# A change to a kernel

A Trainium2 kernel in raw Bass. Each change is traced through the code before it is run; then its result is given, and at the end why.

## The inputs

From the reference program:

~~~python
D_MODEL = 1024
BATCH = 1
SEQ = 512
DEPTH = 2
GRID_W = 64
CTX_LEN = 256
CONV_W = 1024
CONV_K = 3
N_HEADS = 8
N_KV_HEADS = 2
HEAD_DIM = 128
GROUP = N_HEADS // N_KV_HEADS
Q_BLOCK = 128
ROPE_THETA = 10000.0
ROPE_AXIS_DIM = HEAD_DIM // 2
ROPE_PAIRS = ROPE_AXIS_DIM // 2
ATTN_SCALE = HEAD_DIM ** -0.5
GLA_HEADS = 4
GLA_DK = D_MODEL // 2
GLA_DV = D_MODEL
GLA_DKH = GLA_DK // GLA_HEADS
GLA_DVH = GLA_DV // GLA_HEADS
GLA_RANK = 16
GLA_TAU = 16.0
GLA_CHUNK = 64
N_BRANCH = 3
EPS = 1e-6
IN_SPLITS = (CONV_W, CONV_W, CONV_W, CONV_W,
             N_HEADS * HEAD_DIM, N_KV_HEADS * HEAD_DIM, N_KV_HEADS * HEAD_DIM,
             N_HEADS * HEAD_DIM,
             GLA_DK, GLA_DK, GLA_DV, GLA_RANK, GLA_RANK, GLA_DV,
             N_BRANCH * D_MODEL)
IN_WIDTH = sum(IN_SPLITS)
DEPTH_2 = 1
HEAD_DIM_2 = 64
A_HEADS = 4
A_VDIM = 2 * HEAD_DIM_2
B_HEADS = 8
B_KV_HEADS = 2
B_WINDOW = 128
C_HEADS = 8
C_KV_HEADS = 2
CMP_BLOCK = 32
CMP_STRIDE = 16
CMP_HIDDEN = 256
def setup_inputs(seed=0):
    out = dict(first_inputs(seed))
    for name, value in second_inputs(seed + 1).items():
        if name != "x":
            out[name + "_2"] = value
    return out
def setup_inputs(seed=0):
    import zlib
    import numpy as np
    out = dict(_drawn_inputs(seed))
    spreads = {}
    factors = {'g_post': 3.087,
     'q_norm_g': 8.0,
     'k_norm_g': 8.0,
     'b_decay_fwd': 8.0,
     'b_decay_bwd': 8.0,
     'gla_norm_g': 7.551,
     'b_gate': 8.0,
     'sinks_2': 50.693,
     'qk_gain_2': 3.066,
     'diff_subln_2': 4.12}
    for name, (base, spread) in spreads.items():
        noise = np.random.default_rng([zlib.crc32(name.encode()), seed]).standard_normal(out[name].shape)
        drawn = base * np.exp(spread * noise) if base else spread * noise
        out[name] = __import__('jax').numpy.asarray(drawn.astype(out[name].dtype))
    for name, factor in factors.items():
        out[name] = (out[name] * factor).astype(out[name].dtype)
    return out
~~~

## The kernel

This version passes the check below. Parts that the changes do not touch are left out, as marked.

~~~python
from contextlib import ExitStack, contextmanager
import numpy as np
import concourse.bass as bass
from concourse import mybir
F32 = mybir.dt.float32
F32R = mybir.dt.float32r
ACT = mybir.ActivationFunctionType
ALU = mybir.AluOpType
AX = mybir.AxisListType
ds = bass.ds
P = 128
D = 1024
KT = D // P
LAT, CTX = 512, 256
ALL = LAT + CTX
LT, CT = LAT // P, CTX // P
# ... lines 17 to 36 left out
AQ, AK, AV = 0, 512, 1024
# ... lines 38 to 44 left out
NB2 = 31
BUCKETS = 32
TOE = LAT + P - 1
FF = 4096
R_BADA, R_GPRE, R_GPOST, R_CONV, R_GLAG, R_BG, R_QG, R_KG, R_C = 0, 24, 32, 40, 64, 66, 90, 91, 92
# ... lines 50 to 55 left out
def phases_to(name):
    return PHASES.index(name) + 1
S_GAIN, S_SUB, S_MIX, S_MLP = 0, 8, 9, 17
S_ROWS = 25
RING = 4
# ... lines 61 to 93 left out
    return np.concatenate([np.asarray(v, np.float32) for v in c.values()], axis=1)
# ... lines 95 to 102 left out
def constants2():
    dist = LAT - 1 - np.arange(TOE)
    n = np.maximum(dist, 0)
    nf = np.maximum(n, 1).astype(np.float32)
    large = 16 + (np.log(nf / np.float32(16)) / np.float32(np.log(128 / 16)) * 16).astype(np.int32)
    bucket = np.where(n < 16, n, np.minimum(large, BUCKETS - 1))
    out = np.zeros((P, 2 * (TOE + 1) + 2 * LT * 32), np.float32)
    for w, ok in enumerate((dist >= 0, (dist >= 0) & (dist < 128))):
# ... lines 111 to 117 stand in the diff
    m[:, 1, :, :NB2] = np.where(keep, 0, NEG)
    return out
class Steps:
    def __init__(self, eng, sem):
        self.eng, self.sem, self.base, self.k = eng, sem, 0, 0
    def __call__(self, ins):
        ins.then_inc(self.sem, 1)
        self.k += 1
    def settle(self):
        self.eng.wait_ge(self.sem, self.base + self.k)
    @contextmanager
    def loop(self, i, n, per):
        start = self.base + self.k
        self.base, self.k = start + i * per, 0
        yield
        assert self.k == per, (self.k, per)
        self.base, self.k = start + n * per, 0
class Turns:
    def __init__(self, size):
        self.size, self.k, self.add = size, 0, 0
# ... lines 138 to 141 left out
    def number(self):
        return self.k + self.add * self.size
    def next(self):
        self.k += 1
# ... lines 146 to 148 left out
    def loop(self, i, n, per):
        assert per % self.size == 0, per
        start = self.k
        self.add = i * (per // self.size)
        yield
        assert self.k == start + per, (self.k - start, per)
        self.k, self.add = start + n * per, 0
N_INPUTS = 3 + 10 * DEPTH + 5
def two_blocks(nc, a, out, stop=None):
    ctx = ExitStack()
    with ctx:
        def sb(name, shape):
            return ctx.enter_context(nc.sbuf_tensor(name, shape, F32))
        def sem(name):
            return ctx.enter_context(nc.semaphore(name))
# ... lines 164 to 172 left out
        def as_part(x):
            at = x.offset
# ... lines 175 to 190 left out
        stage, zz = sb("stage", [P, ALL]), sb("zz", [P, 2, ALL])
# ... lines 192 to 215 left out
        ident, ones, blk, anti, rot = (const(n) for n in ("ident", "ones", "blk", "anti", "rot"))
# ... lines 217 to 277 left out
        cmask = con2[:, 2 * (TOE + 1):].rearrange("p (k t c) -> p k t c", k=2, t=LT)
        vA = take_con(LT, 512)
        vB, vS, vW = (take_con(LT, P) for _ in range(3))
        y2 = take(12, LAT, at=0)
        acc2 = acc
        kB, kS, kW = take(LAT, at=base), take(LAT), take(LAT)
        gates = take(LT, 24)
        kc = take(64)
        vc = take(2, 64)
        lam, sinkb = small[:, 50:54], small[:, 54:62]
        stat2 = small[:, 64:96].rearrange("p (a b) -> p a b", a=4)
        n2sq, n2ln, n2rs, n2raw = take(LAT), take(LAT), take(LAT), take(LAT)
        assert used[0] >= base + 4 * ALL
        base2 = used[0]
# ... lines 292 to 297 left out
        w1v = take(16, 256, at=base2)
        tk = take(2, LAT, at=4096)
        posrow = take(2, P)
        pos = take(2, 16)
        tpos = take(2, 2 * NB2, 16)
# ... lines 303 to 315 stand in the diff
        h3 = take(KT, LAT)
        ob = take(LT, D, at=0)
        def parts(hi, lo):
            return as_part(hi), as_part(lo)
        roundA = rounded.rearrange("p (f n) -> p f n", f=KT)
        round2 = rounded.rearrange("p (f n) -> p f n", f=12)
        hP = parts(xT[:], hT[:])
# ... lines 323 to 329 left out
        def bank(b, n=512):
            return ps[:, b * 512:b * 512 + n]
# ... lines 332 to 336 left out
        w_used = sem("w_used")
        w_rounded, w_split = sem("w_rounded"), sem("w_split")
# ... lines 339 to 343 left out
        phase, inputs_in, out_done = sem("phase"), sem("inputs_in"), sem("out_done")
# ... lines 345 to 361 left out
        zf_tanh, zz_done = sem("zf_tanh"), sem("zz_done")
        gin_landed, acc_made = [sem(f"gin_landed{s}") for s in range(4)], sem("acc_made")
        relb_ready = sem("relb_ready")
        in2, tab2_turned, rows_done, rows_kept = sem("in2"), sem("tab2_turned"), sem("rows_done"), sem("rows_kept")
        rows_mm, lam_sum, w1_in, hid_ready, hid_done = (sem(n) for n in ("rows_mm", "lam_sum", "w1_in", "hid_ready", "hid_done"))
        tk_twice = sem("tk_twice")
        hx_ready, gelu_arg, gelu_tanh = sem("hx_ready"), sem("gelu_arg"), sem("gelu_tanh")
# ... lines 369 to 390 stand in the diff
            if isinstance(j, int):
# ... lines 392 to 398 stand in the diff
            return [(0, LAT)] + ([(LAT, ALL)] if n == ALL else [])
        def gla_units(l):
            fwd = [4, 5, 0, 1, 2, 3]
            bwd = [5, 4, 3, 2, 1, 0]
# ... lines 403 to 419 left out
        GLA_FILL = [[6, 6, 6, 6], [7, 6, 6, 5]]
        GLA_PLACES = [[12, 12, 12, 12], [13, 12, 12, 12]]
        def gla_fillers(l, i):
            gates = [(2, f) for f in range(KT)] + [(0, f) for f in range(KT)]
            first = sum(GLA_FILL[l][:i]) - 2 * i
            mine = gates[first:first + GLA_FILL[l][i] - 2]
            return [(None, 2 * i), (None, 2 * i + 1)] + mine
        def fill_edges(l, i):
            steps, places = KT * GLA_FILL[l][i], GLA_PLACES[l][i]
# ... lines 429 to 442 left out
        def _(sp):
            tiles = Turns(RING)
            def load(src, kt=KT, m=P):
                if not (isinstance(tiles.number(), int) and tiles.number() < RING):
                    sp.wait_ge(w_used, tiles.number() + 1 - RING)
                v = src.rearrange("(k p) m -> p k m", p=P)
                s = tiles.slot()
                for h in (64, 0):
                    sp.dma_start(ring[h:h + 64, s, 0:kt, 0:m], v[h:h + 64]).then_inc(w_landed[s], 16)
                tiles.next()
            def rows(dst, r, src, c0=0):
# ... lines 454 to 572 left out
            sp.dma_start(sinkb, a["sinks_2"].to_broadcast([P, 8])).then_inc(in2, 16)
            keep_x(LAT, KT)
            for c in (AV + 2 * P, AV + 3 * P, BV, CKV + 3 * P, BK, CKV + 2 * P, CKV + 4 * P, CKV + 5 * P):
                load(w[:, c:c + P])
            load(w[:, CG:CG + 24], m=24)
            def load_halves(c, i):
                sp.wait_ge(w_used, tiles.number() + 1 - RING)
# ... lines 580 to 599 stand in the diff
                    for s in range(2):
                        load(w[:, ds(i * 256 + MG2 + b * D + s * P, P)])
                        src = wbr[:, ds(i * 256 + s * P, P)]
                        if b == 0:
                            load(src, 4)
                        else:
                            sp.wait_ge(w_used, tiles.number() + 1 - RING)
# ... lines 607 to 627 left out
        def _(pool):
            tiles, splits = Turns(RING), Turns(RING)
            v = nc.gpsimd
            def split(kt=KT, m=P):
                s, h = tiles.slot(), splits.slot()
                pool.wait_ge(w_landed[s], tiles.earlier() * 32 + 32)
                pool.wait_ge(w_used, tiles.number() + 1 - RING)
                raw = ring[:, s, 0:kt, 0:m]
                hi = rounded_tile(h)[:, 0:kt, 0:m]
                v.tensor_tensor(hi, raw, ones[:, 0:m].unsqueeze(1).to_broadcast([P, kt, m]), ALU.mult).then_inc(w_rounded, 1)
                pool.wait_ge(w_rounded, splits.number() + 1)
                v.tensor_tensor(ringR[:, s, 0:kt, 0:m], raw, hi.bitcast(F32), ALU.subtract).then_inc(w_split, 1)
# ... lines 640 to 670 left out
        def _(pe):
            tiles, uses, splits = Turns(RING), Turns(2), Turns(RING)
# ... lines 673 to 679 left out
            def all_read():
                for s in range(2):
                    pe.wait_ge(pair_free[s], uses.uses_of(s))
# ... lines 683 to 686 left out
            def this_tile():
                return rounded_tile(splits.slot()), ringR[:, tiles.slot()]
# ... lines 689 to 693 left out
            def product_of_parts(o, w, x, first, last):
                mm(o, w[0], x[0], first, False)
                mm(o, w[0], x[1], False, False)
                return mm(o, w[1], x[0], False, last)
# ... lines 698 to 845 left out
                    def turn(t, free):
                        pe.wait_ge(prob_done, u0 + t + 1)
                        pe.wait_ge(*free)
                        for s in range(NT if t < LT else CT):
                            x = nc.tensor.transpose(bank(4, 1024)[:, s * P:(s + 1) * P],
                                                    prob[:, t % 2, s * P:(s + 1) * P], ident)
                        x.then_inc(turned, 1)
# ... lines 853 to 1016 left out
            def block_norm_mm(c, m, n=LAT):
                pe.wait_ge(sq2_ready, c + 1)
                pe.wait_ge(rs2_ready, c)
                mm(bank(3, n), m, n2sq[:, 0:n], True, True).then_inc(ms2_done, 1)
# ... lines 1021 to 1041 left out
            for kv in range(2):
                nc.tensor.transpose(bank(6 + kv, 16), posrow[0:16, kv], ident[0:16, 0:16]).then_inc(tab2_turned, 1)
# ... lines 1044 to 1062 left out
            pe.wait_ge(hid_ready, 4)
            for g in range(2):
                for k in range(2):
                    o = k * 62 + g * NB2
                    last = mm(bank(2)[0:NB2, g * 64:(g + 1) * 64], hid[:, 1, o:o + NB2], w2v[:, k], k == 0, k == 1)
# ... lines 1068 to 1148 stand in the diff
            for b in range(3):
                with pe.Fori(0, KT // 2) as i, tiles.loop(i, KT // 2, 4), uses.loop(i, KT // 2, 4), splits.loop(i, KT // 2, 4):
                    for s in range(2):
                        turned_tile(hP, LAT)
                        pe.wait_ge(part_lo, parts_made[0])
# ... lines 1154 to 1162 left out
            with pe.Fori(0, 4) as i, tiles.loop(i, 4, 8), uses.loop(i, 4, 2):
                for _ in range(2):
                    pe.wait_ge(pair_free[uses.slot()], uses.earlier())
                    for f in range(4):
# ... lines 1167 to 1170 left out
                        last.then_inc(w_used, 1)
# ... lines 1172 to 1184 left out
        def _(act):
# ... lines 1186 to 1188 left out
            def do(o, i, f, **kw):
                return nc.scalar.activation(o, i, f, **kw)
            def phase_end(name):
                act.drain().then_inc(phase, 1)
                ends[0] += 3
                act.wait_ge(phase, ends[0])
                return name == stop
            def product():
                act.wait_ge(w_used, tiles.number() + 1)
                return uses.slot()
            def release(ins):
                ins.then_inc(pair_free[uses.slot()], 1)
                skip()
            def skip(n=1):
                for _ in range(n):
                    tiles.next()
                    uses.next()
# ... lines 1206 to 1208 left out
            def inverse_root(dst, lnbuf, src, count, sem_read=None):
                ins = do(lnbuf, src, ACT.Ln, scale=1.0 / count, bias=eps)
                if sem_read is None:
                    own(ins)
                    own.settle()
                else:
                    ins.then_inc(sem_read[0], 1)
                    act.wait_ge(*sem_read)
                return do(dst, lnbuf, ACT.Exp, scale=-0.5)
# ... lines 1218 to 1316 left out
                    def exp(t):
                        w = ALL if t < LT else CTX
                        act.wait_ge(max_done, u0 + t + 1)
                        do(bank(6, w), bank(6, w), ACT.Exp, scale=HD ** -0.5, bias=stat[:, t % 2, 1:2],
                           accum_out=stat[:, t % 2, 2:3]).then_inc(exp_done, 1)
# ... lines 1322 to 1463 left out
            def square2(c, src, n=LAT):
                act.wait_ge(ms2_done, c)
                do(n2sq[:, 0:n], src, ACT.Square).then_inc(sq2_ready, 1)
            def root2(c, count, n=LAT):
                act.wait_ge(ms2_done, c + 1)
                act.wait_ge(n2_ready, c)
                inverse_root(n2rs[:, 0:n], n2ln[:, 0:n], bank(3, n), count).then_inc(rs2_ready, 1)
# ... lines 1471 to 1473 left out
            def keep(c, src):
                act.wait_ge(n2_ready, c)
                return do(n2raw, src, ACT.Copy)
            def normed2(c):
                p = product()
                square2(c, bank(2 * p))
                release(keep(c, bank(2 * p)))
                root2(c, 64)
# ... lines 1482 to 1503 left out
            for kv in range(2):
                act.wait_ge(hid_done, kv + 1)
                do(hx[:, 2 * kv, 0:124], bank(6 - 2 * kv, 124), ACT.Copy).then_inc(hx_ready, 1)
                act.wait_ge(gelu_arg, kv + 1)
                do(hx[:, 2 * kv + 1, 0:124], hx[:, 2 * kv + 1, 0:124], ACT.Tanh, scale=GELU).then_inc(gelu_tanh, 1)
            act.wait_ge(hid_done, 3)
            square2(3, bank(0, 2 * NB2), 2 * NB2)
            root2(3, 64, 2 * NB2)
            act.wait_ge(hid_done, 4)
# ... lines 1513 to 1564 stand in the diff
            for b in range(3):
                with act.Fori(0, KT // 2) as i, tiles.loop(i, KT // 2, 4), uses.loop(i, KT // 2, 4):
                    for s in range(2):
                        p = product()
# ... lines 1569 to 1592 left out
            for t in range(LT):
                act.wait_ge(out_turned, t + 1)
                do(ob[:, t], pair(uses.slot(), 1024), ACT.Copy).then_inc(out_copied, 1)
# ... lines 1596 to 1598 left out
        def _(dve):
# ... lines 1600 to 1603 left out
            def phase_end(name):
                dve.drain().then_inc(phase, 1)
                ends[0] += 3
                dve.wait_ge(phase, ends[0])
                return name == stop
            def stt(o, a0, s, a1, op0, op1):
                return v.scalar_tensor_tensor(out=o, in0=a0, scalar=s, in1=a1, op0=op0, op1=op1)
            def product():
                dve.wait_ge(w_used, tiles.number() + 1)
                return uses.slot()
            def release(ins):
                ins.then_inc(pair_free[uses.slot()], 1)
                skip()
            def skip(n=1):
                for _ in range(n):
                    tiles.next()
                    uses.next()
            def all_read():
                for s in range(2):
                    dve.wait_ge(pair_free[s], uses.uses_of(s))
# ... lines 1624 to 1660 left out
            for l in range(DEPTH):
# ... lines 1662 to 1724 left out
                    def maximum(t):
                        w = ALL if t < LT else CTX
                        st = stat[:, t % 2]
                        dve.wait_ge(scores_done, u0 + t + 1)
                        own(v.reduce_max(st[:, 0:1], bank(6, w), AX.X))
                        own.settle()
                        v.tensor_scalar(st[:, 1:2], st[:, 0:1], -HD ** -0.5, None, ALU.mult).then_inc(max_done, 1)
# ... lines 1732 to 1924 left out
                for f in range(KT):
                    own(v.tensor_tensor(y[:, f, 0:n], y[:, f, 0:n], rs[:, 0:n], ALU.mult))
                    own.settle()
                    for k, (lo, hi) in enumerate(spans(n)):
                        ins = stt(xT[:, f, lo:hi], y[:, f, lo:hi], gpost[:, f, k:k + 1], xT[:, f, lo:hi], ALU.mult, ALU.add)
# ... lines 1930 to 1946 left out
            scol = par2[:, S_SUB:S_SUB + 1]
            own(v.tensor_scalar(scol, scol, 1.0 - LAM0, None, ALU.mult))
            dve.wait_ge(in2, 64)
            for k in range(2):
                own(v.tensor_tensor(lamp, lamb[:, 128 * k:128 * k + 64], lamb[:, 128 * k + 64:128 * k + 128], ALU.mult))
                own.settle()
                v.tensor_reduce(lam[:, k:k + 1], lamp, AX.X, ALU.add).then_inc(lam_sum, 1)
                dve.wait_ge(lam_sum, k + 1)
            normed_h(S_MIX, hP)
            def normed_tile(c, dst, gain):
                dve.wait_ge(rs2_ready, c + 1)
                stt(dst, n2raw, gain, n2rs, ALU.mult, ALU.mult).then_inc(n2_ready, 1)
            def gain(g):
                return par2[:, S_GAIN + g:S_GAIN + g + 1]
# ... lines 1961 to 1972 left out
            for kv in range(2):
                for g in range(2):
                    dve.wait_ge(tk_twice, 2 * kv + g + 1)
                    for r in range(2):
                        half = slice(r * 64, (r + 1) * 64)
                        src = bank(2 * kv + g)[half]
                        win = bass.AP(src.tensor, src.offset + r, [list(src.ap[0]), [16, NB2], [2, 16]])
                        ins = v.tensor_tensor(tpos[half, kv, g * NB2:(g + 1) * NB2], win,
                                              pos[half, kv].unsqueeze(1).to_broadcast([64, NB2, 16]), ALU.add)
                        if (g, r) == (1, 1):
                            ins.then_inc(hid_ready, 1)
# ... lines 1984 to 1986 left out
            for kv in range(2):
# ... lines 1988 to 1996 left out
                own(stt(u_, u_, 1.0, x_, ALU.add, ALU.mult))
                own.settle()
                v.tensor_scalar(hid[:, kv, 0:124], u_, 0.5, None, ALU.mult).then_inc(hid_ready, 1)
            dve.wait_ge(rs2_ready, 4)
# ... lines 2001 to 2077 stand in the diff
            for b in range(3):
                with dve.Fori(0, KT // 2) as i, tiles.loop(i, KT // 2, 4), uses.loop(i, KT // 2, 4), \
                        own.loop(i, KT // 2, 2):
                    for s in range(2):
                        skip()
# ... lines 2083 to 2114 left out
            with dve.Fori(0, 4) as i, tiles.loop(i, 4, 8), uses.loop(i, 4, 2):
                for s in range(2):
                    for _ in range(3):
                        tiles.next()
                    dve.wait_ge(w_used, tiles.number() + 1)
# ... lines 2120 to 2125 left out
def kernel(**inputs):
# ... lines 2127 to 2131 left out
    arrays, args = {}, {}
    given = dict(inputs, con=constants(), con2=constants2())
    for name, value in given.items():
        v = _np.ascontiguousarray(value)
        arrays[f"in_{name}"] = v
        args[name] = nc.dram_tensor(f"in_{name}", v.shape, _mybir.dt.from_np(v.dtype), kind="ExternalInput").ap()
# ... lines 2138 to 2142 left out
~~~

## The check

Each version is built for the chip and then run in the instruction-level simulator with its race detector on. The run must end, and the outputs must be finite and agree with the reference within bounds. A version can fail by a data race, a semaphore race, a deadlock, NaN or inf, wrong values, a read of memory that it has not written, or a refusal by the build. The simulator fills memory that was never written with NaN and refuses most reads of bytes that still belong to an earlier tile.

## Change 1, to the kernel above

~~~diff
--- before.py
+++ after.py
@@ -111,7 +111,7 @@
         b = np.where(ok, bucket, BUCKETS)
         out[b, w * (TOE + 1) + np.arange(TOE)] = 1
     t = np.arange(LAT)
-    keep = (np.arange(NB2)[None] * 16 + 31 <= t[:, None]).reshape(LT, P, NB2).transpose(1, 0, 2)
+    keep = (np.arange(NB2)[None] * 16 + 31 <= t[:, None]).reshape(LT, P, NB2)[:, ::-1].transpose(1, 0, 2)
     base = 2 * (TOE + 1)
     m = out[:, base:].reshape(P, 2, LT, 32)
     m[:, 0, :, :NB2] = keep
@@ -303,13 +303,14 @@
         w2k, w2v = take(2, P), take(2, 64)
         hid = take(2, 128)
         hx = take(4, 128)
-        qt_ = take(4, LAT, at=base2)
-        wb = take(5, LAT)
-        prob2 = take(4, LAT)
+        qt_ = take(2, 4, LAT, at=base2)
+        wb = take(2, 5, LAT)
+        prob2 = take(3, LAT)
+        pTcmp = take(LAT)
         assert used[0] <= more
-        vAh = take(LT, P, at=KT * ALL)
-        pT2 = take(2, LT, LAT)
-        pTcmp = take(LAT)
+        pT2 = take(3 * LT, LAT, at=KT * ALL)
+        rawA, sqA, rsA = stage[:, 0:LAT], zz[:, 0, 0:LAT], zz[:, 1, 0:LAT]
+        nsink = sb("nsink", [P, 8])[:]
         tha2, tmp2 = take(LAT, at=base2), take(LAT)
         U = take(FF // P, LAT, at=0)
         rl = take(LAT)
@@ -369,22 +370,41 @@
         bias_in, sq2_ready, ms2_done, rs2_ready = sem("bias_in"), sem("sq2_ready"), sem("ms2_done"), sem("rs2_ready")
         n2_ready, scores2, max2, exp2 = sem("n2_ready"), sem("scores2"), sem("max2"), sem("exp2")
         prob2_ready, turned2, pT2_ready, pv2 = sem("prob2_ready"), sem("turned2"), sem("pT2_ready"), sem("pv2")
+        sqA_ready, msA_done, rsA_ready, nA_ready = sem("sqA_ready"), sem("msA_done"), sem("rsA_ready"), sem("nA_ready")
+        fill_kept, gates_turned = sem("fill_kept"), sem("gates_turned")
         o2_read, relu_ready, out_turned, out_copied = sem("o2_read"), sem("relu_ready"), sem("out_turned"), sem("out_copied")
         rows_dram = nc.dram_tensor("bias_rows", [20, TOE + 1], F32).ap()
         heads2, turns2 = [], 0
-        for kind, g, subs in (("A", 0, ("c0", "c1")), ("B", 0, ("b",)), ("B", 1, ("b",)),
-                              ("C", 0, ("sel", "win", "cmp")), ("C", 1, ("sel", "win", "cmp"))):
-            for qt in range(LT):
+        for i in range(4):
+            pT_use = 7 * i
+            for kind, g, subs in (("A", 0, ("c",)), ("B", 0, ("b",)), ("B", 1, ("b",)),
+                                  ("C", 0, ("sel", "win", "cmp")), ("C", 1, ("sel", "win", "cmp"))):
                 for sub in subs:
-                    lo = max(qt - 1, 0) * P if kind == "B" else 0
-                    w = NB2 if sub == "cmp" else (qt + 1) * P - lo
-                    tn = None if sub == "c0" else turns2
-                    turns2 += tn is not None
-                    heads2.append(dict(kind=kind, g=g, qt=qt, sub=sub, lo=lo, w=w, turn=tn,
-                                       end=qt == LT - 1 and sub == subs[-1]))
-        NS2 = len(heads2)
+                    for qt in range(LT):
+                        lo = max(qt - 1, 0) * P if kind == "B" else 0
+                        w = NB2 if sub == "cmp" else (qt + 1) * P - lo
+                        for part in ("c0", "c1") if sub == "c" else (sub,):
+                            heads2.append(dict(i=i, kind=kind, g=g, qt=qt, sub=part, lo=lo, w=w, turn=turns2,
+                                               use=None if sub == "cmp" else pT_use))
+                        turns2 += 1
+                    pT_use += sub != "cmp"
+        NS2 = len(heads2) // 4
         NORM0 = 4
-        LEAD = 3
+        VALUES_AT = [("A", 0, 8, 2), ("B", 0, 17, 2), ("B", 1, 19, 2), ("C", 0, 28, 3), ("C", 1, 40, 3)]
+        PV_BEFORE = {("A", "c1"): (-1, 4), ("B", 0): (0, 0), ("B", 1): (0, 0), ("sel", 0): (0, 1), ("win", 0): (0, 2),
+                     ("sel", 1): (0, 3), ("win", 1): (0, 4), ("cmp", 0): (0, 0), ("cmp", 1): (0, 4)}
+        def values_before(u):
+            at, k = PV_BEFORE[("A", "c1") if u["kind"] == "A" else ("B", u["g"]) if u["kind"] == "B" else (u["sub"], u["g"])]
+            return max((u["i"] + at) * 5 + k, 0)
+        FILL_AT = [2, 3, 4, 5, 6, 6, 7, 7]
+        def fill_event(c, i):
+            return NORM0 + 4 * (i + 1) + c
+        def turned_round(x):
+            dims = [list(d) for d in x.ap]
+            assert dims[-1] == [1, P]
+            return bass.AP(x.tensor, x.offset + P - 1, dims[:-1] + [[-1, P]])
+        def pT_slot(use):
+            return use % 3 * LT
         def mm(o, l, r, first, last):
             return nc.tensor.matmul(o, l, r, start=first, stop=last)
         def row(buf, j, lo=0, hi=None):
@@ -392,7 +412,7 @@
                 return buf[:, j, lo:hi]
             return buf[:, ds(j, 1), lo:hi].rearrange("p a n -> p (a n)")
         def score_bank(n, w):
-            return bank((6, 7, 0, 2)[n % 4], w)
+            return bank((6, 7, 0, 3)[n % 4], w)
         def col(buf, j):
             return buf[:, j:j + 1] if isinstance(j, int) else buf[:, ds(j, 1)]
         def spans(n):
@@ -580,20 +600,22 @@
                 s = tiles.slot()
                 for g in (1, 0):
                     sp.dma_start(ring[:, s, :, g * 64:(g + 1) * 64],
-                                 w[:, ds(i * 64 + c + g * 256, 64)].rearrange("(k p) m -> p k m", p=P))\
+                                 w[:, i * 64 + c + g * 256:i * 64 + c + g * 256 + 64].rearrange("(k p) m -> p k m", p=P))\
                         .then_inc(w_landed[s], 16)
                 tiles.next()
             sp.wait_ge(rows_kept, 48)
-            with sp.Fori(0, 4) as i, tiles.loop(i, 4, 4):
-                load(w[:, ds(i * P + AQ, P)])
-                load(w[:, ds(i * P + AK, P)])
+            for i in range(4):
+                load(w[:, i * P + AQ:i * P + AQ + P])
+                load(w[:, i * P + AK:i * P + AK + P])
                 load_halves(BQ, i)
                 load_halves(CQ2, i)
-                sp.wait_ge(phase, 3 * phases_to("cmp"))
-                sp.wait_ge(scores2, i * NS2)
-                for k in (4, 3, 2, 1, 0):
-                    r = rows_dram[ds(i + 4 * k, 1), 0:LAT]
-                    sp.dma_start(wb[:, k], bass.AP(r.tensor, r.offset, [[1, P], [1, LAT]])).then_inc(bias_in, 16)
+                if i == 0:
+                    sp.wait_ge(phase, 3 * phases_to("cmp"))
+                if i > 1:
+                    sp.wait_ge(max2, (i - 1) * NS2)
+                for k in range(5):
+                    r = rows_dram[i + 4 * k:i + 4 * k + 1, 0:LAT]
+                    sp.dma_start(wb[:, i % 2, k], bass.AP(r.tensor, r.offset, [[1, P], [1, LAT]])).then_inc(bias_in, 16)
             for b in range(3):
                 wbr = a["w_branch_2"][0, b]
                 with sp.Fori(0, KT // 2) as i, tiles.loop(i, KT // 2, 4):
@@ -1068,81 +1090,108 @@
             last.then_inc(hid_done, 1)
             if phase_end("cmp"):
                 return
-            with pe.Fori(0, 4) as i, tiles.loop(i, 4, 4), uses.loop(i, 4, 4), splits.loop(i, 4, 4):
-                c0 = i * 5 + NORM0
-                s0, t0 = i * NS2, i * turns2
-                pe.wait_ge(exp2, i * NS2)
-                for c in range(4):
-                    turned_tile(hP, LAT)
-                    if c:
-                        block_norm_mm(c0 + (c - 1), blk)
-                block_norm_mm(c0 + 3, blk)
-                pe.wait_ge(n2_ready, c0 + 4)
-                pe.wait_ge(bias_in, i * 80 + 80)
-                def scores(n):
-                    u = heads2[n]
-                    b = score_bank(n, u["w"])
-                    pe.wait_ge(exp2, s0 + max(n - 3, 0))
-                    g, q0 = u["g"] * 64, u["qt"] * P
-                    if u["kind"] == "A":
-                        g = 64 * (u["sub"] == "c1")
-                        q, k = qt_[g:g + 64, 0, q0:q0 + P], qt_[g:g + 64, 1]
-                    elif u["kind"] == "B":
-                        q, k = qt_[g:g + 64, 2, q0:q0 + P], kB[g:g + 64]
-                    else:
-                        q, k = qt_[g:g + 64, 3, q0:q0 + P], (kW if u["sub"] == "win" else kS)[g:g + 64]
-                    if u["sub"] == "cmp":
-                        mm(b, q, kc[g:g + 64, u["g"] * NB2:(u["g"] + 1) * NB2], True, False)
-                        mm(b, ident, cmask[:, 1, u["qt"], 0:NB2], False, True).then_inc(scores2, 1)
-                    else:
-                        slot = {"A": 0, "B": 1, "C": 3}[u["kind"]] + u["g"]
-                        mm(b, q, k[:, u["lo"]:u["lo"] + u["w"]], True, False)
-                        mm(b, anti, wb[:, slot, LAT - u["w"]:LAT], False, True).then_inc(scores2, 1)
-                def turn(n):
-                    u = heads2[n]
-                    tn = u["turn"]
-                    if tn is None:
-                        return
-                    pe.wait_ge(prob2_ready, t0 + tn + 1)
-                    pe.wait_ge(pT2_ready, t0 + (tn - 1) if tn else i * turns2)
-                    src = prob2[:, (n - 1 if u["kind"] == "A" else n) % 4]
-                    if u["sub"] == "cmp":
-                        last = nc.tensor.transpose(bank(4 + tn % 2)[0:NB2, 0:P], src[:, 0:NB2], ident)
-                    else:
-                        for k in range(u["w"] // P):
-                            last = nc.tensor.transpose(bank(4 + tn % 2)[:, k * P:(k + 1) * P], src[:, k * P:(k + 1) * P], ident)
-                    last.then_inc(turned2, 1)
-                def values(n):
-                    u = heads2[n]
-                    g = u["g"] * 64
-                    pe.wait_ge(pT2_ready, t0 + u["turn"] + 1)
-                    pe.wait_ge(o2_read, i * 3 + {"A": 0, "B": 1, "C": 2}[u["kind"]])
-                    if u["kind"] == "A":
-                        for s in range(LT):
-                            last = mm(bank(1)[:, s * P:], vAh[:, s], pT2[:, 0, s, s * P:], s == 0, s == LT - 1)
-                    elif u["kind"] == "B":
-                        for t in range(LT):
-                            for s in range(max(t - 1, 0), t + 1):
-                                last = mm(bank(1)[g:g + 64, t * P:(t + 1) * P], vB[:, s, g:g + 64],
-                                          pT2[:, 0, s, t * P:(t + 1) * P], s == max(t - 1, 0), s == t)
-                    else:
-                        for s in range(LT):
-                            mm(bank(1)[g:g + 64, s * P:], vS[:, s, g:g + 64], pT2[:, 0, s, s * P:], s == 0, False)
-                            mm(bank(1)[g:g + 64, s * P:], vW[:, s, g:g + 64], pT2[:, 1, s, s * P:], False, False)
-                        last = mm(bank(1)[g:g + 64, :], vc[0:NB2, u["g"]], pTcmp[0:NB2], False, True)
+            for c in range(4):
+                turned_tile(hP, LAT)
+                if c:
+                    block_norm_mm(NORM0 + c - 1, blk)
+            block_norm_mm(NORM0 + 3, blk)
+            all_read()
+            fill_steps = [0]
+            def scores(n):
+                u = heads2[n]
+                b, qs = score_bank(n, u["w"]), qt_[:, u["i"] % 2]
+                pe.wait_ge(prob2_ready, max(n - 3, 0))
+                pe.wait_ge(n2_ready, NORM0 + 4 * u["i"] + {"A": 2, "B": 3, "C": 4}[u["kind"]])
+                g, q0 = u["g"] * 64, u["qt"] * P
+                if u["kind"] == "A":
+                    g = 64 * (u["sub"] == "c1")
+                    q, k = qs[g:g + 64, 0, q0:q0 + P], qs[g:g + 64, 1]
+                elif u["kind"] == "B":
+                    q, k = qs[g:g + 64, 2, q0:q0 + P], kB[g:g + 64]
+                else:
+                    q, k = qs[g:g + 64, 3, q0:q0 + P], (kW if u["sub"] == "win" else kS)[g:g + 64]
+                k = kc[g:g + 64, u["g"] * NB2:(u["g"] + 1) * NB2] if u["sub"] == "cmp" else k[:, u["lo"]:u["lo"] + u["w"]]
+                mm(b, q, k, True, True).then_inc(scores2, 1)
+            def turn(n):
+                u = heads2[n]
+                if u["sub"] == "c0":
+                    return
+                tn = u["turn"]
+                pe.wait_ge(prob2_ready, n + 1)
+                pe.wait_ge(pT2_ready, max(tn - 1, 0))
+                src = prob2[:, tn % 3]
+                if u["sub"] == "cmp":
+                    last = nc.tensor.transpose(bank(4 + tn % 2)[0:NB2, 0:P], src[:, 0:NB2], ident)
+                else:
+                    for k in range(u["w"] // P):
+                        last = nc.tensor.transpose(bank(4 + tn % 2)[:, k * P:(k + 1) * P], src[:, k * P:(k + 1) * P], ident)
+                last.then_inc(turned2, 1)
+            def values(i, kind, g, step, per):
+                mine = [u for u in heads2 if u["i"] == i and u["kind"] == kind and u["g"] == g]
+                at = [pT_slot(u["use"]) for u in mine if u["qt"] == 0 and u["use"] is not None]
+                rows = slice(g * 64, g * 64 + 64)
+                if step == 0:
+                    pe.wait_ge(pT2_ready, mine[-1]["turn"] + 1)
+                    pe.wait_ge(o2_read, i * 3 + {"A": 0, "B": 1, "C": 2}[kind])
+                    if kind == "B":
+                        pe.wait_ge(rsA_ready, i + 1)
+                steps = []
+                if kind == "A":
+                    for s in range(LT):
+                        steps.append([(bank(1)[:, s * P:], vA[:, s, i * P:(i + 1) * P], pT2[:, at[0] + s, s * P:],
+                                       s == 0, s == LT - 1)])
+                elif kind == "B":
+                    for t in range(LT):
+                        steps.append([(bank(1)[rows, t * P:(t + 1) * P], vB[:, s, rows], pT2[:, at[0] + s, t * P:(t + 1) * P],
+                                       s == max(t - 1, 0), s == t) for s in range(max(t - 1, 0), t + 1)])
+                else:
+                    for s in range(LT):
+                        steps.append([(bank(1)[rows, s * P:], vS[:, s, rows], pT2[:, at[0] + s, s * P:], s == 0, False)])
+                        steps.append([(bank(1)[rows, s * P:], vW[:, s, rows], pT2[:, at[1] + s, s * P:], False, False)])
+                    steps.append([(bank(1)[rows, :], vc[0:NB2, g], pTcmp[0:NB2], False, True)])
+                for args in sum(steps[step * per:(step + 1) * per], []):
+                    last = mm(*args)
+                if (step + 1) * per >= len(steps):
                     last.then_inc(pv2, 1)
-                for n in range(LEAD):
-                    scores(n)
-                for n in range(NS2):
-                    if n + LEAD < NS2:
-                        scores(n + LEAD)
-                    ended = n > 0 and heads2[n - 1]["end"]
-                    if ended:
-                        values(n - 1)
+            def fill(i):
+                at, k = divmod(fill_steps[0], KT)
+                if k == 0:
+                    pe.wait_ge(w_split, splits.number() + 1)
+                    pe.wait_ge(rs2_ready, fill_event(at % 4, i))
+                w = this_tile()
+                last = product_of_parts(bank(2), [t[:, k] for t in w], [x[:, k, 0:LAT] for x in hP], k == 0, k == KT - 1)
+                if k == KT - 1:
+                    last.then_inc(w_used, 1)
+                    tiles.next()
+                    splits.next()
+                fill_steps[0] += 1
+            mm(bank(1, 96), anti, gates.rearrange("p t m -> p (t m)"), True, True).then_inc(gates_turned, 1)
+            pe.wait_ge(n2_ready, NORM0 + 4)
+            for n in range(3):
+                scores(n)
+            for n in range(4 * NS2 + 3):
+                i, m = divmod(n, NS2)
+                if n + 3 < 4 * NS2:
+                    scores(n + 3)
+                if n < 4 * NS2:
                     turn(n)
-                    if ended and heads2[n - 1]["kind"] == "A":
-                        block_norm_mm(c0 + 4, ones)
-                values(NS2 - 1)
+                for kind, g, first, per in VALUES_AT:
+                    j, o = divmod(n - first, NS2)
+                    count = 2 if kind != "C" else 3
+                    if 0 <= j < 4 and o < count:
+                        values(j, kind, g, o, per)
+                if i < 3:
+                    for _ in range(FILL_AT.count(m % 10)):
+                        fill(i)
+                    if m % 10 == 8:
+                        c = fill_event(m // 10, i)
+                        pe.wait_ge(fill_kept, 4 * i + m // 10 + 1)
+                        pe.wait_ge(sq2_ready, c + 1)
+                        mm(bank(2), blk, n2sq, True, True).then_inc(ms2_done, 1)
+                if i < 4 and m == 13:
+                    pe.wait_ge(sqA_ready, i + 1)
+                    pe.wait_ge(o2_read, 3 * i + 1)
+                    mm(bank(1), ones, sqA, True, True).then_inc(msA_done, 1)
             if phase_end("heads"):
                 return
             parts_made[0] += 12
@@ -1513,52 +1562,56 @@
             own(do(vc[0:NB2], bank(2)[0:NB2, 0:128].rearrange("p (g d) -> p g d", g=2), ACT.Copy))
             if phase_end("cmp"):
                 return
-            with act.Fori(0, 4) as i, tiles.loop(i, 4, 4), uses.loop(i, 4, 4), own.loop(i, 4, 2 * LT + 5):
-                c0 = i * 5 + NORM0
-                s0, t0 = i * NS2, i * turns2
-                for c in range(4):
-                    normed2(c0 + c)
-                def exp(n):
-                    u = heads2[n]
-                    st = stat2[:, n % 4]
-                    act.wait_ge(max2, s0 + n + 1)
-                    before = [x["turn"] for x in heads2[:max(n - 2, 0)] if x["turn"] is not None] if n >= 4 else []
-                    if n >= 4 and heads2[n - 4]["turn"] is not None and heads2[n - 3]["turn"] is not None:
-                        before = before[:-1]
-                    act.wait_ge(turned2, t0 + (before[-1] + 1) if before else i * turns2)
-                    if u["kind"] == "B":
-                        own(do(st[:, 4:5], st[:, 6:7], ACT.Exp))
-                    do(prob2[:, n % 4, 0:u["w"]], score_bank(n, u["w"]), ACT.Exp, bias=st[:, 1:2],
-                       accum_out=st[:, 2:3]).then_inc(exp2, 1)
-                heads_done = [0]
-                def copy(n):
-                    u = heads2[n]
-                    tn = u["turn"]
-                    if tn is None:
-                        return
-                    act.wait_ge(turned2, t0 + tn + 1)
-                    act.wait_ge(pv2, i * 5 + heads_done[0])
-                    q0 = u["qt"] * P
-                    if u["sub"] == "cmp":
-                        ins = do(pTcmp[0:NB2, q0:q0 + P], bank(4 + tn % 2)[0:NB2, 0:P], ACT.Copy)
-                    else:
-                        k0, k1 = u["lo"] // P, u["lo"] // P + u["w"] // P
-                        ins = do(pT2[:, int(u["sub"] == "win"), k0:k1, q0:q0 + P],
-                                 bank(4 + tn % 2, u["w"]).rearrange("p (s q) -> p s q", q=P), ACT.Copy)
-                    ins.then_inc(pT2_ready, 1)
-                exp(0)
-                for n in range(NS2):
-                    if n + 1 < NS2:
-                        exp(n + 1)
-                    copy(n)
-                    if n and heads2[n - 1]["end"] and heads2[n - 1]["kind"] == "A":
-                        root2(c0 + 4, P)
-                    if heads2[n]["end"]:
-                        heads_done[0] += 1
-                        if heads2[n]["kind"] == "A":
-                            act.wait_ge(pv2, i * 5 + 1)
-                            square2(c0 + 4, bank(1))
-                            keep(c0 + 4, bank(1)).then_inc(o2_read, 1)
+            for c in range(4):
+                normed2(NORM0 + c)
+            def exp(n):
+                u = heads2[n]
+                st = stat2[:, n % 4]
+                act.wait_ge(max2, n + 1)
+                if u["kind"] == "B":
+                    sink = sinkb[:, u["i"] + 4 * u["g"]:u["i"] + 4 * u["g"] + 1]
+                    own(do(st[:, 4:5], sink, ACT.Exp, bias=st[:, 1:2]))
+                b = score_bank(n, u["w"])
+                do(b, b, ACT.Exp, scale=-1.0, bias=st[:, 1:2], accum_out=st[:, 2:3]).then_inc(exp2, 1)
+            def copy(n):
+                u = heads2[n]
+                if u["sub"] == "c0":
+                    return
+                tn = u["turn"]
+                act.wait_ge(turned2, tn + 1)
+                act.wait_ge(pv2, values_before(u))
+                q0 = u["qt"] * P
+                if u["sub"] == "cmp":
+                    ins = do(turned_round(pTcmp[0:NB2, q0:q0 + P]), bank(4 + tn % 2)[0:NB2, 0:P], ACT.Copy)
+                else:
+                    k0 = pT_slot(u["use"]) + u["lo"] // P
+                    ins = do(turned_round(pT2[:, k0:k0 + u["w"] // P, q0:q0 + P]),
+                             bank(4 + tn % 2, u["w"]).rearrange("p (s q) -> p s q", q=P), ACT.Copy)
+                ins.then_inc(pT2_ready, 1)
+            exp(0)
+            exp(1)
+            for n in range(4 * NS2):
+                i, m = divmod(n, NS2)
+                if n + 2 < 4 * NS2:
+                    exp(n + 2)
+                copy(n)
+                c = fill_event(m // 10, i)
+                if i < 3 and m % 10 == 7:
+                    product()
+                    square2(c, bank(2))
+                    keep(c, bank(2)).then_inc(fill_kept, 1)
+                    tiles.next()
+                if i < 3 and m % 10 == 9:
+                    act.wait_ge(ms2_done, c + 1)
+                    inverse_root(n2rs, n2ln, bank(2), 64).then_inc(rs2_ready, 1)
+                if m == 11:
+                    act.wait_ge(pv2, 5 * i + 1)
+                    act.wait_ge(nA_ready, i)
+                    do(sqA, bank(1), ACT.Square).then_inc(sqA_ready, 1)
+                    do(rawA, bank(1), ACT.Copy).then_inc(o2_read, 1)
+                if m == 14:
+                    act.wait_ge(msA_done, i + 1)
+                    inverse_root(rsA, rsA, bank(1), P).then_inc(rsA_ready, 1)
             if phase_end("heads"):
                 return
             round_rows(y2P, y2, LAT)
@@ -2001,77 +2054,84 @@
             stt(kc[:, 0:62], bank(0, 62), par2[:, S_GAIN + 5:S_GAIN + 6], n2rs[:, 0:62], ALU.mult, ALU.mult).then_inc(n2_ready, 1)
             if phase_end("cmp"):
                 return
-            own2 = sum(1 + {"c0": 2, "c1": 2, "b": 3, "sel": 1, "win": 1, "cmp": 2}[u["sub"]] for u in heads2)
-            with dve.Fori(0, 4) as i, tiles.loop(i, 4, 4), uses.loop(i, 4, 4), \
-                    own.loop(i, 4, own2 + 1):
-                c0 = i * 5 + NORM0
-                s0, t0 = i * NS2, i * turns2
-                dve.wait_ge(pv2, i * 5)
-                own(v.tensor_scalar(vAh, vA[:, :, ds(i * P, P)], 1.0, None, ALU.mult))
-                for c, g in enumerate((0, 1, 2, 4)):
-                    normed_tile(c0 + c, qt_[:, c], gain(g))
-                skip(4)
-                def maximum(n):
-                    u = heads2[n]
-                    st = stat2[:, n % 4]
-                    dve.wait_ge(scores2, s0 + n + 1)
+            def normed_query(c, dst, g, which):
+                if which == 1:
+                    return normed_tile(c, dst, g)
+                dve.wait_ge(rs2_ready, c + 1)
+                blocks = [x.rearrange("p (t q) -> p t q", q=P) for x in (dst, n2raw, n2rs)]
+                stt(turned_round(blocks[0]), blocks[1], g, blocks[2], ALU.mult, ALU.mult).then_inc(n2_ready, 1)
+            own(v.tensor_scalar(nsink, sinkb, -1.0, None, ALU.mult))
+            for c, g in enumerate((0, 1, 2, 4)):
+                normed_query(NORM0 + c, qt_[:, 0, c], gain(g), c)
+            skip(4)
+            for _ in range(12):
+                tiles.next()
+            dve.wait_ge(gates_turned, 1)
+            own(v.tensor_copy(gates, bank(1, 96).rearrange("p (t m) -> p t m", m=24)))
+            def maximum(n):
+                u = heads2[n]
+                st = stat2[:, n % 4]
+                dve.wait_ge(scores2, n + 1)
+                if n % NS2 == 0:
+                    dve.wait_ge(bias_in, u["i"] * 80 + 80)
+                own.settle()
+                least = nsink[:, u["i"] + 4 * u["g"]:u["i"] + 4 * u["g"] + 1] if u["kind"] == "B" else 3e38
+                slot = {"A": 0, "B": 1, "C": 3}[u["kind"]] + u["g"]
+                bias = cmask[:, 1, u["qt"], 0:NB2] if u["sub"] == "cmp" else wb[:, u["i"] % 2, slot, LAT - u["w"]:LAT]
+                b = score_bank(n, u["w"])
+                v.tensor_tensor_reduce(out=b, in0=b, in1=bias, scale=-1.0, scalar=least, op0=ALU.add, op1=ALU.min,
+                                       accum_out=st[:, 1:2]).then_inc(max2, 1)
+            def normalise(n):
+                u = heads2[n]
+                st, tn = stat2[:, n % 4], u["turn"]
+                e, pr = score_bank(n, u["w"]), prob2[:, tn % 3, 0:u["w"]]
+                dve.wait_ge(exp2, n + 1)
+                dve.wait_ge(turned2, max(tn - 2, 0))
+                if u["kind"] == "B":
+                    own(v.tensor_tensor(st[:, 2:3], st[:, 2:3], st[:, 4:5], ALU.add))
                     own.settle()
-                    own(v.reduce_max(st[:, 0:1], score_bank(n, u["w"]), AX.X))
+                own(v.reciprocal(st[:, 3:4], st[:, 2:3]))
+                own.settle()
+                share = st[:, 3:4]
+                if u["sub"] == "c0" or u["kind"] == "B":
+                    ins = v.tensor_scalar(pr, e, share, None, ALU.mult)
+                elif u["sub"] == "c1":
+                    own(v.tensor_tensor(st[:, 5:6], share, lam[:, 0:1], ALU.mult))
                     own.settle()
-                    if u["kind"] == "B":
-                        sink = sinkb[:, ds(i + 4 * u["g"], 1)]
-                        own(v.tensor_scalar(st[:, 1:2], st[:, 0:1], sink, -1.0, ALU.max, ALU.mult))
+                    dve.wait_ge(prob2_ready, n)
+                    ins = stt(pr, e, st[:, 5:6], pr, ALU.mult, ALU.add)
+                else:
+                    k = {"cmp": 0, "sel": 1, "win": 2}[u["sub"]]
+                    o = u["i"] * 3 + 12 * u["g"] + k
+                    gate = gates[:, u["qt"], o:o + 1]
+                    if u["sub"] == "cmp":
+                        own(v.tensor_tensor(st[:, 5:6], share, gate, ALU.mult))
                         own.settle()
-                        ins = v.tensor_scalar(st[:, 6:7], st[:, 1:2], sink, None, ALU.add)
+                        ins = stt(pr, e, st[:, 5:6], cmask[:, 0, u["qt"], 0:NB2], ALU.mult, ALU.mult)
                     else:
-                        ins = v.tensor_scalar(st[:, 1:2], st[:, 0:1], -1.0, None, ALU.mult)
-                    ins.then_inc(max2, 1)
-                def normalise(n):
-                    u = heads2[n]
-                    st = stat2[:, n % 4]
-                    pr = prob2[:, n % 4, 0:u["w"]]
-                    dve.wait_ge(exp2, s0 + n + 1)
-                    if u["kind"] == "B":
-                        own(v.tensor_tensor(st[:, 2:3], st[:, 2:3], st[:, 4:5], ALU.add))
-                        own.settle()
-                    own(v.reciprocal(st[:, 3:4], st[:, 2:3]))
-                    own.settle()
-                    if u["sub"] == "c0":
-                        own(v.tensor_scalar(pr, pr, st[:, 3:4], None, ALU.mult))
-                        return
-                    if u["sub"] == "c1":
-                        own(v.tensor_tensor(st[:, 5:6], st[:, 3:4], lam[:, 0:1], ALU.mult))
-                        own.settle()
-                        p0 = prob2[:, (n - 1) % 4, 0:u["w"]]
-                        ins = stt(p0, pr, st[:, 5:6], p0, ALU.mult, ALU.add)
-                    elif u["kind"] == "B":
-                        ins = v.tensor_scalar(pr, pr, st[:, 3:4], None, ALU.mult)
-                    else:
-                        k = {"cmp": 0, "sel": 1, "win": 2}[u["sub"]]
-                        gate = gates[:, u["qt"], ds(i * 3 + 12 * u["g"] + k, 1)]
-                        if u["sub"] == "cmp":
-                            own(v.tensor_tensor(st[:, 5:6], st[:, 3:4], gate, ALU.mult))
-                            own.settle()
-                            ins = stt(pr, pr, st[:, 5:6], cmask[:, 0, u["qt"], 0:NB2], ALU.mult, ALU.mult)
-                        else:
-                            ins = v.tensor_scalar(pr, pr, st[:, 3:4], gate, ALU.mult, ALU.mult)
-                    ins.then_inc(prob2_ready, 1)
-                def outputs(n):
-                    u = heads2[n]
-                    if u["kind"] == "A":
-                        normed_tile(c0 + 4, row(y2, i), scol)
-                    elif u["g"] == 1:
-                        nh = sum(x["end"] for x in heads2[:n + 1])
-                        dve.wait_ge(pv2, i * 5 + nh)
-                        v.tensor_copy(row(y2, i + (4 if u["kind"] == "B" else 8)), bank(1)).then_inc(o2_read, 1)
-                maximum(0)
-                for n in range(NS2):
-                    if n + 1 < NS2:
-                        maximum(n + 1)
-                    normalise(n)
-                    if n >= 2 and heads2[n - 2]["end"]:
-                        outputs(n - 2)
-                outputs(NS2 - 1)
+                        ins = v.tensor_scalar(pr, e, share, gate, ALU.mult, ALU.mult)
+                ins.then_inc(prob2_ready, 1)
+            def copy_out(i, values, at):
+                dve.wait_ge(pv2, 5 * i + values)
+                v.tensor_copy(row(y2, at + i), bank(1)).then_inc(o2_read, 1)
+            maximum(0)
+            maximum(1)
+            for n in range(4 * NS2):
+                i, m = divmod(n, NS2)
+                if n + 2 < 4 * NS2:
+                    maximum(n + 2)
+                normalise(n)
+                if m % 10 == 2 and n > 2 and (m > 2 or i < 4) and n // 10 - 1 < 12:
+                    j, c = divmod(n // 10 - 1, 4)
+                    normed_query(fill_event(c, j), qt_[:, (j + 1) % 2, c], gain((0, 1, 2, 4)[c]), c)
+                if m == 17:
+                    dve.wait_ge(rsA_ready, i + 1)
+                    stt(row(y2, i), rawA, scol, rsA, ALU.mult, ALU.mult).then_inc(nA_ready, 1)
+                if m == 22:
+                    copy_out(i, 3, 4)
+                if m == 4 and i:
+                    copy_out(i - 1, 5, 8)
+            copy_out(3, 5, 8)
             if phase_end("heads"):
                 return
             keep_rest(y2P, y2, LAT)
~~~

### Trace

1. The diff, in order.
 - `keep`: rows reversed inside each 128-query block.
 - Arena: `qt_` and `wb` doubled, `prob2` 4 to 3 slots, `pTcmp` moved, `vAh` gone, `pT2` now 12 x 512 words. `rawA`/`sqA`/`rsA` lie in `stage`/`zz`; `nsink` is new.
 - `heads2` unrolled over four i, with the qt loop now inside the sub loop. New semaphores and tables. Score banks become 6, 7, 0, 3.
 - SP: a Python loop; bias waits become `phase` at i=0, nothing at i=1, and `max2` for i>1. Destination is `wb[:, i % 2, k]`.
 - PE, ACT, DVE: one software pipeline over 160 heads, the next projections filled into bank 2, values in bank 1, turns in banks 4/5.

2. Counts. Per i: A 8 entries, B 4+4, C 12+12, so NS2 = 40. Turns per i: 4+8+24 = 36. `pT_use` advances 1+1+1+2+2 = 7, matching `7 * i`.

3. Reversal. Row p now holds query q0+127-p. The old bias was `anti` times `wb`, row 127-p for query p. The new row p takes `wb` row p, the same pairing. The mask is reversed in the constant, and gates pass once through `anti` in bank 1. K (`which == 1`) is not reversed. The ACT copy through `turned_round` restores query order; its last dim is `[1, P]` for `pTcmp`, for `pT2` and for the rearranged query, so its assertion holds. This closes.

4. Softmax. `tensor_tensor_reduce` yields -(s+bias), with minimum -max, seeded by `nsink` or 3e38. ACT computes exp(-1*b + min) = exp(s-max). The sink gives exp(sink-max). One tensor input is PSUM and the other SBUF, and the write is fp32, which the PSUM rules allow.

5. Score banks. `scores(n)` reuses bank n%4 after `prob2_ready >= n-3`, so normalise(n-4) has finished. First trip of bank 3: scores(3) follows n2_ready 8, hence the norm's read of bank 3. Trip 40: issued at PE iteration 37, it waits for n2_ready 4+4+2 = 10; fills c=0 and c=1 are normed at DVE n=12 and n=22. Scores 56 needs 12, supplied at n=42. No cycle there.

6. `prob2`: slot tn%3 waits for `turned2 >= tn-2`, so turn tn-3 is done. c0 and c1 share a slot, and c1 waits for `prob2_ready >= n`. Turn banks: `pT2_ready >= tn-1` covers the copy of tn-2.

7. Statistics. maximum(n) follows normalise(n-3), so exp(n-4) was already awaited. `own.settle()` also orders the `gates` and `nsink` writes.

8. `pT2` slots mod 3. A(i) replaces C0's window of i-1 and waits for 5i-1. B0/B1 replace C1's two and wait for 5i. sel0 waits for A (1), win0 for B0 (2), sel1 for B1 (3), win1 for C0 (4). Values run at 8, 17, 19, 28 and 40, before those copies' turns at 16, 20, 28, 32, and for the next A and B at 40 and 48. `pTcmp` waits for 5i, then 5i+4. Last C1 values are at n=160 to 162, inside range(163).

9. Bank 1. Values A at 8 and 9 give pv2 5i+1; ACT reads at 11; PE's norm at 13 waits for `o2_read`; ACT reads at 14; B waits for `rsA_ready`. DVE copies at m=22, then at m=4 of the next i. C waits for o2_read 3i+2. `sqA`, `rawA` and `rsA` reuse is held by `nA_ready`. Ordered.

10. Fill. Steps per ten heads: 1+1+1+1+2+2 = 8 = KT. Twelve tiles over i<3. PE, ACT and DVE each advance 4+12 tiles, and `uses` advances 4 on each. Bank 2: ACT keeps at 7, PE overwrites at 8 after `fill_kept`, the root reads at 9, and the next fill waits for `rs2_ready`. First events: c=8 waits for ms2_done 8. Closed.

11. Space. `qt_`, `wb`, `prob2` and `pTcmp` take 4096+5120+1536+512 = 11264 words against `more`, whose definition is left out, so the total cannot be formed. `pT2` runs from 6144 to 12288; `y2` ends at 6144.

12. Does the bias wait know which DMAs it counts? Batch i=0 is five DMAs on `bias_in`, total 80. DVE waits at n=0 for `bias_in, u["i"] * 80 + 80` = 80. Can batch 1 start before that wait is met? Between them SP has only the four loads of i=1, each waiting `w_used, tiles.number() + 1 - RING`. Those are met by PE's four initial `turned_tile(hP, LAT)` calls.

13. Does PE need the bias before those uses? The old PE wait `pe.wait_ge(bias_in, i * 80 + 80)` is gone, and so is SP's `sp.wait_ge(scores2, i * NS2)`. The initial projections take `w_split` and norm semaphores; `bias_in` is only waited on by DVE in `maximum`. The new guard is `if i > 1`, so SP at i=1 waits for nothing downstream of it. Batch 0 and batch 1 can both be in flight on one semaphore, and increments of either can make 80.

14. Could queue order save it? The Trainium skill's DMA page says that completion is not FIFO per issuing engine, and that two in-flight DMAs sharing one semaphore let a wait pass early from the later one's engine increments. `wb[:, 0]` could then be read unlanded. Real time favours batch 0, since 96 matmul steps separate them, but nothing orders it.

15. Middle trip. Batch 2 waits for `max2 >= 40`, which follows the wait for 80, but the wait for 160 comes at maximum(40). Batch 2's increments are therefore unordered with the wait for 160. Batch 3 waits for max2 80, unordered with the wait for 240. The fault repeats at every i. Buffer reuse itself is safe: batch 2 overwrites slot 0 after 40 maxima.

16. Weighing. Banks, slots and counts close, and no cycle was found. The exposed point is `bias_in`: its waits at 80, 160 and 240 can each be met by increments of the following batch on every schedule that the printed waits permit. It is met first at n=0. An early read of `wb` would be the consequence, but the ambiguous semaphore wait is the primary fault. The forecast is a semaphore race on `bias_in`.

Verdict before the run: it fails with a semaphore race (chance of passing: 21 in 100).

### Result

The version failed with a semaphore race.

~~~text
SemaphoreRace: DVE (I-25457) waits for semaphore $201 bias_in >= 80, which can be met by SP (I-1146) (incremented it to 16), SP (I-1147) (incremented it to 32), SP (I-1148) (incremented it to 48), SP (I-1149) (incremented it to 64), SP (I-1150) (incremented it to 80) and also by SP (I-1163) (incremented it to 96), SP (I-1164) (incremented it to 112), SP (I-1165) (incremented it to 128), SP (I-1166) (incremented it to 144), SP (I-1167) (incremented it to 160): on hardware the wait may pass after either.
~~~

## Trying a fix

Steps 12 to 15 found this. I-1146 to I-1150 are batch 0, raising `bias_in` to 80; I-1163 to I-1167 are batch 1, raising it to 160. A repair can separate adjacent batches. One semaphore per `wb` slot does so and keeps batch 1 early.

~~~diff
--- before.py
+++ after.py
@@ -368,5 +368,6 @@
         tk_twice = sem("tk_twice")
         hx_ready, gelu_arg, gelu_tanh = sem("hx_ready"), sem("gelu_arg"), sem("gelu_tanh")
-        bias_in, sq2_ready, ms2_done, rs2_ready = sem("bias_in"), sem("sq2_ready"), sem("ms2_done"), sem("rs2_ready")
+        bias_in = [sem(f"bias_in{s}") for s in range(2)]
+        sq2_ready, ms2_done, rs2_ready = sem("sq2_ready"), sem("ms2_done"), sem("rs2_ready")
         n2_ready, scores2, max2, exp2 = sem("n2_ready"), sem("scores2"), sem("max2"), sem("exp2")
         prob2_ready, turned2, pT2_ready, pv2 = sem("prob2_ready"), sem("turned2"), sem("pT2_ready"), sem("pv2")
@@ -616,5 +617,5 @@
                 for k in range(5):
                     r = rows_dram[i + 4 * k:i + 4 * k + 1, 0:LAT]
-                    sp.dma_start(wb[:, i % 2, k], bass.AP(r.tensor, r.offset, [[1, P], [1, LAT]])).then_inc(bias_in, 16)
+                    sp.dma_start(wb[:, i % 2, k], bass.AP(r.tensor, r.offset, [[1, P], [1, LAT]])).then_inc(bias_in[i % 2], 16)
             for b in range(3):
                 wbr = a["w_branch_2"][0, b]
@@ -2074,5 +2075,5 @@
                 dve.wait_ge(scores2, n + 1)
                 if n % NS2 == 0:
-                    dve.wait_ge(bias_in, u["i"] * 80 + 80)
+                    dve.wait_ge(bias_in[u["i"] % 2], u["i"] // 2 * 80 + 80)
                 own.settle()
                 least = nsink[:, u["i"] + 4 * u["g"]:u["i"] + 4 * u["g"] + 1] if u["kind"] == "B" else 3e38
~~~

Each semaphore carries two batches, with waits at 80 and 160. Batch 2 follows `max2` at 40, hence the wait of `maximum(0)`; batch 3 follows `max2` at 80, hence the wait of `maximum(40)`. Nothing comes after the second batch on either. The patch costs one more semaphore, and a left-out use of `bias_in` would break the build, which is unlikely. The larger risk is a second fault in the new pipeline, hidden by the early stop, though its banks and counts close. Chance of passing: 77 in 100.

The patched version passed the check.

The run confirms that splitting `bias_in` by slot removes the race. No run was made on a chip, and the pass does not test the three hunks apart. It is a cure and keeps the double buffer and the early load of batch 1, for one more semaphore. SP could instead wait for `max2` at `(i - 1) * NS2 + 1` from i = 1 on, giving up part of that overlap; that version was not run.

## Why change 1 failed

The rule is in the message and in the Trainium skill's DMA page: the engines of a DMA finish independently, and two in-flight DMAs on one semaphore can fill each other's count.

Before the change, `sp.wait_ge(scores2, i * NS2)` held each batch back. PE had already waited for the previous batch before those scores, so one batch at most was open. A chip could read unlanded `wb[:, 0]`; the gap in time makes that unlikely, and it was not run.

The trace in hindsight. The trace's forecast was right. Steps 12 and 13 decided it, and they hold. Two phrases overstate the fault. Step 15 says that it repeats at every i, but the wait for 320 at i = 3 has no later batch. Step 16 says that the ambiguity exists on every schedule, where the printed waits only leave some schedules in which the next batch's increments meet the wait. Step 15's further races at 160 and 240 follow from the code, but the message names only the wait for 80; the patched version has none of them. Recounted: 40 heads and 36 turns per i, 11264 words, and 4 x 8 x 3 = 96 matmuls. The space left open in step 11 is settled by the build, where `assert used[0] <= more` held, and the pass found no fault in the bank and slot orders of steps 5 to 10. The 96 of step 14 leans on `turned_tile`, whose body is left out.

To carry over. When DMA destinations are double-buffered so that a second batch may start early, check each wait on the completion semaphore: a later batch on the same semaphore must be ordered after that wait, or after the increments that it counts. One semaphore per buffer is one way to get this, if the buffer's reuse is itself ordered after the wait; making the next batch wait is another.
